# A change to a kernel

A Trainium2 kernel in raw Bass for eight cores. Each change is traced through the code before it is run; then its result is given, and at the end why.

## The inputs

From the reference program:

~~~python
D_MODEL = 1024
BATCH = 1
SEQ = 512
DEPTH = 1
CHUNK = 64
Q_BLOCK = 128
D_MIX = D_MODEL
DIFF_HEADS = 4
DIFF_QK_DIM = 64
DIFF_V_DIM = 2 * DIFF_QK_DIM
DIFF_WIDTH = DIFF_HEADS * DIFF_V_DIM
MLA_HEADS = 4
MLA_Q_RANK = 256
MLA_KV_RANK = 128
MLA_NOPE_DIM = 128
MLA_ROPE_DIM = 64
MLA_QK_DIM = MLA_NOPE_DIM + MLA_ROPE_DIM
MLA_V_DIM = 128
MLA_WIDTH = MLA_HEADS * MLA_V_DIM
ROPE_THETA = 10000.0
REL_BUCKETS = 32
REL_MAX_DIST = 128
RMS_EPS = 1e-6
NEG_INF = -1e30
COL_DIFF_Q = DIFF_HEADS * 2 * DIFF_QK_DIM
COL_DIFF_K = DIFF_HEADS * 2 * DIFF_QK_DIM
COL_DIFF_V = DIFF_WIDTH
COL_MLA_CQ = MLA_Q_RANK
COL_MLA_CKV = MLA_KV_RANK
COL_MLA_KR = MLA_ROPE_DIM
COL_GATE = D_MIX
IN_COLS = COL_DIFF_Q + COL_DIFF_K + COL_DIFF_V + COL_MLA_CQ + COL_MLA_CKV + COL_MLA_KR + COL_GATE
ML_HEADS = 4
ML_HEAD_DIM = 256
ML_W = ML_HEADS * ML_HEAD_DIM
ML_CHUNK = 64
SC_W = D_MODEL
CONV_K = 3
SB_HEADS = 16
SB_HEAD_DIM = 64
SB_W = SB_HEADS * SB_HEAD_DIM
SB_BLOCK = 128
N_BRANCH = 3
def setup_inputs(seed=0):
    out = dict(first_inputs(seed))
    for name, value in second_inputs(seed + 1).items():
        if name != "x":
            out[name + "_2"] = value
    return out
def setup_inputs(seed=0):
    import zlib
    import numpy as np
    out = dict(_drawn_inputs(seed))
    spreads = {}
    factors = {'ada_b': 3.335,
     'diff_q_norm': 8.0,
     'diff_k_norm': 6.876,
     'diff_lambda': 4.624,
     'diff_sub_norm': 2.951,
     'mla_q_a_norm': 8.0,
     'mla_kv_a_norm': 7.912,
     'mla_q_norm': 8.0,
     'mla_k_norm': 8.0,
     'ml_norm_g_2': 18.099,
     'norm_mlp_g_2': 9.589,
     'norm_final_g_2': 23.374}
    for name, (base, spread) in spreads.items():
        noise = np.random.default_rng([zlib.crc32(name.encode()), seed]).standard_normal(out[name].shape)
        drawn = base * np.exp(spread * noise) if base else spread * noise
        out[name] = __import__('jax').numpy.asarray(drawn.astype(out[name].dtype))
    for name, factor in factors.items():
        out[name] = (out[name] * factor).astype(out[name].dtype)
    return out
~~~

## The kernel

This version passes the check below. Parts that the changes do not touch are left out, as marked.

~~~python
import math
from contextlib import ExitStack
import numpy as np
import concourse.bass as bass
from concourse import mybir
F32 = mybir.dt.float32
F32R = mybir.dt.float32r
BF16 = mybir.dt.bfloat16
I32 = mybir.dt.int32
ALU = mybir.AluOpType
ACT = mybir.ActivationFunctionType
AX = mybir.AxisListType.X
P = 128
SEQ = 512
D = 1024
TT = SEQ // P
KT = D // P
HK = 4
CH = 512
N_CORES = 8
OWN = SEQ // N_CORES
OWN0 = SEQ - OWN
# ... lines 23 to 25 left out
SPLIT = 2
# ... lines 27 to 35 left out
N_BIAS, EARLY_BIAS, MID_BIAS = SEQ // 32, 5, 11
# ... lines 37 to 54 left out
def shape_constants():
# ... lines 56 to 59 left out
    for j, (_, b) in enumerate(STEPS):
# ... lines 61 to 72 left out
def core_constants(core):
    at = np.arange(SEQ)
# ... lines 75 to 80 left out
    return {
        "k_mask": mask.reshape(P, 2 * TT * OWN),
        "k_rows": np.broadcast_to(rows.reshape(1, 2 * SEQ), (MLH, 2 * SEQ)),
    }, np.tile(past[OWN0 - HALO:OWN0].astype(np.float32), P // HALO).reshape(P, 1)
def build_program(nc, A):
    ctx = ExitStack()
    with ctx:
        build(nc, A, ctx)
# ... lines 89 to 100 left out
def chunk_plan(A):
# ... lines 102 to 105 left out
    add("latent", A["w_in"], 1536, "T", "act", ncols=448)
    for i in range(3):
        add("qkv"[i], A["w_in"], CH * i, "T", "act")
    for i in range(2):
        add("gate", A["w_in"], 1984 + CH * i, "T", "act")
    for i in range(2):
        add("out1", A["w_out"], CH * i, "T", "dve", reverse=True, tiles=TT - 1)
    for i in range(2):
        add("sbk", A["w_in_2"], SB_COL + D + CH * i, "F", "act")
    for i in range(2):
        add("sbv", A["w_in_2"], SB_COL + 2 * D + CH * i, "T", "act")
    h, freed = 0, {"act": 0, "dve": 0}
    for c in plan:
        c["first"], h = h, h + c["halves"]
        c["end"] = h
# ... lines 121 to 127 left out
IF_COL = 4 * D
N_PIECES = 4
PIECE_K = KT // N_PIECES
def group_plan(A):
    w2 = A["w_in_2"]
# ... lines 133 to 136 left out
    groups = [wide("mlq", w2, ML_COL), wide("sbq", w2, SB_COL), wide("wkT", A["w_kT"], 0), wide("mlo", w2, ML_COL + 3 * D),
              wide("scc", w2, SC_COL + D), wide("scu", w2, SC_COL + 2 * D), wide("scb", w2, SC_COL)]
    groups += [wide("gsc", w2, GATE_COL + D), wide("gml", w2, GATE_COL), wide("gsb", w2, GATE_COL + 2 * D),
               wide("psc", A["w_sc_proj"], 0), wide("mlv", w2, ML_COL + 2 * D), wide("pml", A["w_ml_proj"], 0),
               wide("psb", A["w_sb_proj"], 0), wide("out2", A["w_out_2"], 0)]
    up = [wide(f"up{g}", A["w_up"], GRP * g) for g in range(4)]
    down = [wide(f"down{g}", A["w_down"], 0, GRP * g) for g in range(4)]
    return groups + [up[0], up[1], down[0], up[2], down[1], up[3], down[2], down[3]]
def build(nc, A, ctx):
    top = [(nc.sbuf_base + 31) // 32 * 32]
    def at(name, shape, dt=F32, offset=None):
        size = (int(np.prod(shape[1:])) * (2 if dt == BF16 else 4) + 31) // 32 * 32
        if offset is None:
            offset = top[0]
            top[0] += size
        assert offset + size <= nc.sbuf_usable_end, (name, offset, size)
        return nc.alloc_sbuf_tensor_at(name, shape, dt, offset=offset)
# ... lines 154 to 157 left out
            t = at(name, shape, dt, self.o)
            self.o += (int(np.prod(shape[1:])) * (2 if dt == BF16 else 4) + 31) // 32 * 32
            return t
    def sem(name):
        return ctx.enter_context(nc.semaphore(name))
    raw = [at(f"raw{i}", [P, HK * CH]) for i in range(RAW)]
    w_hi_at = top[0]
    w_hi = [at(f"w_hi{i}", [P, HK, CH], F32R) for i in range(SPLIT)]
    w_lo = [at(f"w_lo{i}", [P, HK, CH], F32R) for i in range(SPLIT)]
    cols = at("cols", [P, N_COLS + P + 8])
    ident, four = cols[:, N_COLS:N_COLS + P], cols[0:4, N_COLS + P:]
    tri = at("tri", [P, P], F32R)
    neg_ones = at("neg_ones", [P, P], F32R)
    ones = at("ones", [P, P])
    neg_half = at("neg_half", [P, 64])
    stat = at("stat", [P, 64])
    rstd = at("rstd", [P, 64])
    mod = at("mod", [P, 24])
    scale_cols = at("scale_cols", [P, 8])
    neg_lam = at("neg_lam", [P, 1])
    sub_cols = at("sub_cols", [P, 1])
    rstd_x = at("rstd_x", [P, TT])
# ... lines 180 to 186 stand in the diff
    X = at("residual", [P, TT, D])
    S1 = top[0]
    g1 = at("g1", [P, TT, D], F32, S0)
    r = Region(S0)
    wuq, wuk, wuv = r("wuq", [P, 2, 768]), r("wuk", [P, 512]), r("wuv", [P, 512])
    latT = r("latT", [P, 3, SEQ])
    r = Region(S1)
    cosb, sinb = r("cos", [P, TT, 32]), r("sin", [P, TT, 32])
    keys_at = r.o
    keys, lim_c = r("keys", [P, SEQ]), r("lim_c", [P, TT])
    pro = r.o
    dv, vm = r("dv", [P, TT, 512]), r("vm", [P, TT, 512])
    dq_at = r.o
    dq, dk = r("dq", [P, TT, 512]), r("dk", [P, TT, 512])
    mixed = at("mixed", [P, TT, D], F32, dq_at)
    qm_at = r.o
    qm, km = r("qm", [P, TT, 4, MQK]), r("km", [P, TT, 4, MQK])
    h1_at = r.o
    H1h, H1l = r("h1_hi", [P, KT, SEQ], F32R), r("h1_lo", [P, KT, SEQ], F32R)
    sq_m = at("sq_m", [P, 8, MQK], F32, r.o)
    latent = r("latent", [P, TT, 448])
    rt = [r(f"rt{i}", [P, TT, 32]) for i in range(4)]
# ... lines 209 to 211 left out
    places = r("places", [P, SEQ + P + TT], I32)
    keys_i, thr_i, pos_i = places[:, 0:SEQ], places[:, SEQ:SEQ + P], places[:, SEQ + P:]
    begin, later = r("early", [P, N_EARLY]), r("later", [P, N_LATER])
    lev, place, relb = begin[:, 0:P], begin[:, P:P + 4], begin[:, P + 4:]
    tri_in, lam_row, freq = later[:, 0:P], later[:, P:P + 256], later[:, P + 256:]
    d4 = r("d4", [P, 4])
    wb, wb_part = r("wb", [P, 2, 32]), r("wb_part", [P, 3, 2, 32], BF16)
    lim_i = r("lim_i", [P, P], I32)
    thr, lim = r("thr", [P, P]), r("lim", [P, P])
    steps = r("steps", [P, STEP_RING, SEQ], BF16)
    bias_out = r("bias_out", [P, BIAS_RING, SEQ])
    lam_t = r("lam_t", [P, 128])
    lim_ci = r("lim_ci", [P, TT], I32)
    pos_f = r("pos_f", [P, TT])
    ang, turns, turns2, red = (r(n, [P, TT * 32]) for n in ("ang", "turns", "turns2", "red"))
    sq_scr = r("sq_scr", [P, D])
    c_pad = r("c_pad", [P, 8, 32])
    mod_row = r("mod_row", [P, 2 * D])
    assert r.o <= h1_at
    tmp_n1 = at("tmp_n1", [P, 5, SEQ], F32, h1_at + 2 * KT * SEQ * 4)
    r = Region(qm_at)
    bias = r("bias", [P, 4, SEQ])
# ... lines 234 to 240 stand in the diff
    nmax, sums, rsum = r("nmax", [P, 4]), r("sums", [P, 4]), r("rsum", [P, 4])
    nmax2, sums2, rsum2 = r("nmax2", [P, 4]), r("sums2", [P, 4]), r("rsum2", [P, 4])
    mask, ATM, gate_sum = r("mask", [P, TT, SEQ]), r("ATM", [P, 2, 4, P]), r("gate_sum", [P, D])
    LM = [r(f"LM{i}", [P, SEQ]) for i in range(3)] + [at("LM3", [P, SEQ], F32, keys_at)]
    r = Region(qm_at)
    PAST = SEQ - P
    M1h, M1l = r("m1_hi", [P, KT, PAST], F32R), r("m1_lo", [P, KT, PAST], F32R)
    assert r.o <= h1_at
    sq2_at = r.o
    r = Region(S1)
    Hh, Hl = r("h_hi", [P, KT, SEQ], F32R), r("h_lo", [P, KT, SEQ], F32R)
    post = r.o
    r = Region(post)
    sbk, sbv = r("sbk", [P, KT, SEQ]), r("sbv", [P, TT, D])
    rows_at = r.o
    m1_own = at("m1_own", [P, KT, P], F32, rows_at)
    gif = r("gif", [36, SEQ])
    gf, gx, gF, gM = (r(n, [MLH, SEQ]) for n in ("gf", "gx", "gF", "gM"))
    rows = Region(rows_at)
    gates = [rows(f"sig_{n}", [P, CH]) for n in ("sc", "ml", "sb")]
    conv_at = rows.o
    sc_c, sc_zT = rows("sc_c", [P, CH]), rows("sc_zT", [P, CH])
    assert rows.o <= r.o
    sc_halo = at("sc_halo", [P, GRP * HALO // P], F32, conv_at)
    conv_a, conv_b = (at(f"conv_{n}", [P, KT, OWN], F32, conv_at + 2048 * i) for i, n in enumerate("ab"))
    gf_at = Region(rows_at + 4 * SEQ)
    m_diag, em, em2 = gf_at("m_diag", [MLH, MLH * OWN]), gf_at("em", [MLH, OWN]), gf_at("em2", [MLH, 2 * OWN])
    assert gf_at.o <= rows_at + 8 * SEQ
# ... lines 269 to 286 left out
    vrow = at("vrow", [MLH, 2, SEQ], F32, rows_at - 8 * SEQ)
    r1 = Region(qt_at)
    r1.o += 4 * D
    gate_row, otmp = r1("gate_row", [P, D]), r1("otmp", [P, 2, CH])
    diag = r1("diag", [P, TT, P])
    sq2 = at("sq2", [P, D], F32, sq2_at)
    assert sq2_at + 4 * D <= rows_at
# ... lines 294 to 298 left out
    u_ml, uT_ml = r("u_ml", [P, 2, D]), r("uT_ml", [P, KT, 2, P])
# ... lines 300 to 307 left out
    r = Region(w_hi_at)
# ... lines 309 to 320 left out
    bank = [psum[:, i, :] for i in range(8)]
    bias_d = nc.dram_tensor("bias_scratch", [16, P, SEQ], F32).ap()
    plan, groups = chunk_plan(A), group_plan(A)
    N_HALVES = plan[-1]["end"]
# ... lines 325 to 333 left out
    b_end = sum(c["halves"] for c in plan[:6])
    e_end = plan[7]["end"]
# ... lines 336 to 342 left out
    for h, count in zip(range(e_end + SPLIT, N_HALVES + SPLIT), (4, 4, 4, 4, 4, 8, 6, 2)):
# ... lines 344 to 348 left out
    fill_of = {f: n for n, f in enumerate(fills)}
    slot_buf, slot_from = list(raw), [0] * RAW
    def slots(name, offset, *from_pieces):
        count = len(from_pieces)
        for i, piece in enumerate(from_pieces):
# ... lines 354 to 356 left out
    W_LO = slots("w_lo", w_hi_at + 8192 * SPLIT, piece_at["mlv"], piece_at["mlv"] + 3)
# ... lines 358 to 364 left out
    W_HI = slots("w_hi", w_hi_at, piece_at["up1"] + 3, piece_at["down0"])
# ... lines 366 to 383 left out
    B = chunks("latent", "q", "k", "v", "gate", "gate")
# ... lines 385 to 387 left out
    for i, c in enumerate(plan):
        c["banks"] = [4 * (i % 2) + j for j in range(4)]
        c["prev"] = plan[i - 2] if i >= 2 else None
    for i, c in enumerate(KV):
# ... lines 392 to 406 left out
    late_loaded = sem("late_loaded")
    act_line, dve_line, pool_line = sem("act_line"), sem("dve_line"), sem("pool_line")
    MOD_BANKS = (0, 1, 4, 5)
    MOD_COLS_BANK = (0, 0, 4, 4)
    MIXED_ORDER, MIXED_BANK = (0, 1, 2, 4, 5, 6, 7, 3), (0, 1, 2, 5, 4, 5, 6, 7)
    H1_BANK = (4, 5, 6, 7, 6, 7, 5, 4)
    H_BANK = (4, 5, 6, 7, 0, 1, 2, 3)
    def bias_of(i):
        return (bias_first if i < 4 else bias)[:, i % 4, :]
    def bias_bank(m):
        return bank[2 + m % 2 if m < EARLY_BIAS else 6 + m % 2 if m < MID_BIAS else 3]
    N_IN = 3
    def by_pool(st):
        return st % 8 == 5
    def steps_before(m):
        pool = sum(by_pool(st) for st in range(BIAS_GROUPS * m))
        return BIAS_GROUPS * m - pool, pool
    block = ctx.enter_context(nc.Block())
    def bc(ap, n, w):
        return ap.rearrange("p (n o) -> p n o", o=1).broadcast_to([P, n, w])
    def col(name, i=0, n=1):
        return cols[:, COL[name] + i:COL[name] + i + n]
# ... lines 429 to 441 stand in the diff
            S[name] = sem(name)
        return S[name]
    own_norms = []
    @block.sync
    def _(sp):
        def load(dst, src, signal):
            sp.dma_start(dst, src).then_inc(signal, 16)
        load(places[:, :], A["places"], inputs_loaded)
        load(begin[:, :], A["early"], inputs_loaded)
        by_half = [(c, i) for c in plan for i in range(c["halves"])]
        for n, (what, a) in enumerate(fills):
            slot = fill_slot[n]
            early = what == "piece" and a < N_PIECES
            prev = fills[prev_fill[n]] if prev_fill[n] is not None else None
            first = prev is None or slot >= RAW and (prev[0] == "ada" or prev[0] == "piece" and prev[1] < N_PIECES)
            if not first:
                last_what, last_a = prev
                sp.wait_ge({"ada": ada_done, "half": lo_ready, "piece": pieces_used}[last_what], last_a + 1)
                if last_what == "half" and b_end <= last_a < e_end:
                    sp.wait_ge(s("own_out"), 1)
            elif early and slot not in H_END:
                sp.wait_ge(s("d_o"), 16)
# ... lines 464 to 489 left out
            if what == "ada":
                r0, c0 = HK * P * (ADA_ORDER[a] % 2), CH * (ADA_ORDER[a] // 2)
                w, src, k = CH, A["ada_w"][r0:r0 + HK * P, c0:c0 + CH].rearrange("(k p) n -> p k n", p=P), HK
# ... lines 493 to 501 left out
        for a in range(2):
            sp.dma_start(A["out"][:, CH * a:CH * a + CH], fin[OWN * a:OWN * a + OWN, :]).then_inc(s("out_stored"), 16)
# ... lines 504 to 506 left out
    def _(pool):
        line = Line(pool, pool_line)
        lo_n = [b_end]
        def lo_upto(n):
            while lo_n[0] < min(n, N_HALVES):
                h = lo_n[0]
                w = ncols_of[h]
                pool.wait_ge(hi_ready, h + 1)
                if h == B[-1]["end"]:
                    pool.wait_ge(s("d_max"), 8)
                pool.tensor_tensor(w_lo[h % SPLIT][:, :, 0:w],
                                   slot_buf[fill_slot[fill_of["half", h]]][:, 0:HK * w].rearrange("p (k n) -> p k n", k=HK),
                                   w_hi[h % SPLIT][:, :, 0:w].bitcast(F32), ALU.subtract).then_inc(lo_ready, 1)
                lo_n[0] += 1
# ... lines 521 to 526 left out
        pool.memset(neg_half[:, :], -0.5).then_inc(s("pool_set"), 1)
        pool.wait_ge(s("pool_set"), 1)
        pool.memset(ones[:, :], 1.0).then_inc(s("pool_set"), 1)
        pool.memset(c_pad[:, :, :], 0.0).then_inc(s("pool_set"), 1)
# ... lines 531 to 546 left out
        pool.wait_ge(half_done, B[-1]["end"])
        for t in range(TT):
            ins = pool.tensor_scalar(mask[:, t, :], keys[:, :], lim_c[:, t:t + 1], -NEG, ALU.is_ge, ALU.mult)
        ins.then_inc(s("pool_set"), 1)
        for a in range(N_SS, N_ADA):
            n = fill_of["ada", a]
            pool.wait_ge(*loaded(n))
            w = slot_buf[fill_slot[n]][:, :].rearrange("p (k n) -> p k n", k=HK)
            c0 = CH * ((a - N_SS) // 2)
            acc = gate_sum[:, c0:c0 + CH]
            for k in range(HK):
                line.mark(pool.tensor_scalar(w[:, k, :], w[:, k, :], c_act[:, HK * (a % 2) + k:HK * (a % 2) + k + 1],
                                             None, ALU.mult))
            line.settle()
            for k in range(HK):
                if a % 2 == 0 and k == 0:
                    continue
                in0 = w[:, 0, :] if a % 2 == 0 and k == 1 else acc
                last = pool.tensor_tensor(acc, in0, w[:, k, :], ALU.add)
                if k < HK - 1:
                    line.then(last)
            last.then_inc(ada_done, 1)
# ... lines 569 to 577 stand in the diff
        rsqrt(1, 1)
        lo_upto(E[-1]["end"] + 1)
        rsqrt(1, 2)
        lo_upto(N_HALVES)
        rsqrt(2)
        for _ in range(2):
            rsqrt(1)
            own_norms.append(rs[0])
    @block.tensor
    def _(pe):
        def gemm(c, xh, xl, ready=None, before_bank=None, bank_done=None):
            if c["prev"] is not None:
                pe.wait_ge(freed[c["prev"]["reader"]], c["prev"]["free_at"])
            kind, w = c["kind"], c["ncols"]
            for i in range(c["halves"]):
                h = c["first"] + i
                pe.wait_ge(lo_ready, h + 1)
                wh, wl = w_hi[h % SPLIT], w_lo[h % SPLIT]
                for j in range(c["tiles"] if kind == "T" else w // P):
                    out = bank[c["banks"][j]][:, 0:w] if kind == "T" else bank[c["banks"][j]][:, :]
                    if before_bank is not None:
                        before_bank(i, j)
                    for k in range(HK):
                        kk = (c["halves"] - 1 - i if c["reverse"] else i) * HK + k
                        if j == 0 and ready is not None:
                            pe.wait_ge(ready[0], ready[1] + kk + 1)
                        for a, (ww, xx) in enumerate(((wh, xh), (wh, xl), (wl, xh))):
                            if kind == "T":
                                lhs, rhs = xx[:, kk, j * P:(j + 1) * P], ww[:, k, 0:w]
                            else:
                                lhs, rhs = ww[:, k, j * P:(j + 1) * P], xx[:, kk, :]
                            last = pe.matmul(out, lhs, rhs, start=(i == 0 and k == 0 and a == 0),
                                             stop=(i == c["halves"] - 1 and k == HK - 1 and a == 2))
                    if bank_done is not None and i == c["halves"] - 1 and j < c["tiles"] - 1:
# ... lines 612 to 695 left out
        def latent_transposes():
            pe.wait_ge(freed["act"], B[0]["free_at"])
# ... lines 698 to 734 left out
        def beside_queries(i, j):
            if (i, j) == (0, 1):
                pe.wait_ge(freed["act"], B[0]["free_at"])
# ... lines 738 to 743 left out
        def beside_keys(i, j):
            if j == 2:
                latent_products(i, 1, B[1])
            elif (i, j) == (0, 3):
                pe.wait_ge(s("bias_evacuated"), N_BIAS)
        gemm(B[0], H1h, H1l, ready=(s("h1_lo"), 0), before_bank=beside_latents)
        gemm(B[1], H1h, H1l, before_bank=beside_queries)
        pe.wait_ge(s("latT_ready"), 3)
        gemm(B[2], H1h, H1l, before_bank=beside_keys)
        pe.wait_ge(s("lat_out"), 2)
        gemm(B[3], H1h, H1l, before_bank=lambda i, j: j == 2 and latent_products(2 + i, 0, B[2]))
        pe.wait_ge(s("lat_out"), 4)
        gemm(B[4], H1h, H1l)
        gemm(B[5], H1h, H1l)
        pe.wait_ge(freed["act"], B[4]["free_at"])
        def transposed_out(n):
            sem_, count = evacuated(n)
            pe.wait_ge(s(sem_), count)
        for f, (src, ready) in enumerate(((dq, 2), (dk, 3))):
            pe.wait_ge(s("normed"), ready)
            for n in range(4 * f, 4 * f + 4):
                transposed(src, n % 4, bank[TRD_BANK[n]]).then_inc(s("trd"), 1)
            pe.wait_ge(freed["act"], B[5]["free_at"])
        def latents_transposed(src, pe_src, n0):
            for f in range(6):
                n = n0 + f
                transposed_out(n - 6)
                for t in range(TT):
                    x = src[:, t, f, 0:P] if f < 4 else pe_src[:, t, P * (f - 4):P * (f - 3)]
                    last = pe.transpose(bank[TRD_BANK[n]][:, t * P:(t + 1) * P], x, ident[:, :])
                last.then_inc(s("trd"), 1)
        def diff_logits(i):
# ... lines 776 to 784 stand in the diff
                pe.wait_ge(s("m_max"), i - 1)
            pe.matmul(bank[4 + i % 2][:, :], qnT[:, h, t * P:(t + 1) * P], knT[:, h, :], start=True, stop=False)
            if i % 2:
                for j in (i - 1, i):
                    h, t = latent_item(j)
                    r0 = 64 * (h % 2)
                    pe.matmul(bank[4 + j % 2][:, :], qpT[r0:r0 + 64, h // 2, t * P:(t + 1) * P], kpT[r0:r0 + 64, h // 2, :],
                              start=False, stop=True).then_inc(s("m_qk"), 1)
        def weights_transposed(kind, j):
            out = item_bank(kind)
            pe.wait_ge(s("d_w" if kind == "d" else "m_exp"), j + 1)
            if j >= 1:
                pe.wait_ge(s(kind + "_o"), j)
            src = AM[:, j % 2, :] if kind == "d" else LM[j % 4][:, :]
            for kt in range(4):
                last = pe.transpose(out[:, kt * P:(kt + 1) * P], src[:, kt * P:(kt + 1) * P], ident[:, :])
            last.then_inc(s(kind + "_tr"), 1)
        def values_product(kind, j):
            pe.wait_ge(s(kind + "_at"), j + 1)
            h = j // 4 if kind == "d" else latent_item(j)[0]
            for kt in range(4):
                at_, v = ((AT, dv) if kind == "d" else (ATM, vm))
                last = pe.matmul(item_bank(kind)[:, 0:P], at_[:, j % 2, kt, :], v[:, kt, h * P:(h + 1) * P],
# ... lines 808 to 844 left out
        for a in range(2):
            if a == 1:
                pe.wait_ge(s("pool_set"), 5)
# ... lines 848 to 855 left out
            for n, k in enumerate(MIXED_ORDER[:-1]):
# ... lines 857 to 863 left out
        def own(k):
            return h_own[:, k, OWN0 - (SEQ - P):]
# ... lines 866 to 870 left out
        def own_product(name, x, b, start=True, stop=True, mid=None):
            for i in range(N_PIECES):
                own_piece(name, i, x, b, halves, start, stop)
                if mid is not None and i == 1:
# ... lines 875 to 880 left out
        def own_piece(name, i, x, b, moving=halves, start=True, stop=True, done=1):
            w = piece_of(name, i)
            for k in range(PIECE_K):
                for a, m in enumerate(moving(w, k)):
                    out = bank[b][OWN * a:OWN * a + OWN, :]
                    if moving is by_head:
# ... lines 887 to 938 left out
        def key_weights(h):
            w = piece_of("wkT", h)
            for j in range(2):
                for a, m in enumerate(halves(w, j)):
# ... lines 943 to 1040 left out
        for t in range(TT):
            n = 0
            for k in range(KT):
                for xx, qq in ((Hh, qth), (Hl, qth), (Hh, qtl)):
                    last = pe.matmul(bank[4 + t // 2][:, 256 * (t % 2):256 * (t % 2) + 256], xx[:, k, t * P:(t + 1) * P],
                                     qq[:, k, :], start=(n == 0 and t % 2 == 0), stop=(n == 3 * KT - 1),
# ... lines 1047 to 1224 left out
    def _(act):
        line = Line(act, act_line)
        def wait_chunk(c):
            act.wait_ge(half_done, c["end"])
        def weights_hi(h):
            w, fill = ncols_of[h], fill_of["half", h]
            act.wait_ge(*loaded(fill))
            if h >= SPLIT:
                act.wait_ge(half_done, h - SPLIT + 1)
            act.activation(w_hi[h % SPLIT][:, :, 0:w], slot_buf[fill_slot[fill]][:, 0:HK * w].rearrange("p (k n) -> p k n", k=HK),
                           ACT.Copy).then_inc(hi_ready, 1)
        def evac(c, j, dst, func=ACT.Copy, scale=1.0, src=None):
            b = bank[c["banks"][j]][:, 0:c["ncols"]] if src is None else src
# ... lines 1238 to 1241 left out
        def norm_hi(dst, done, hi_sem, scales, order=range(KT), banks=range(KT), own=None):
            for f in order:
                act.wait_ge(done[f // 4], f % 4 + 1)
                ins = act.activation(dst[:, f, 0:PAST], bank[banks[f]][:, 0:PAST], ACT.Copy, scale=scales(f))
                if own is not None:
# ... lines 1247 to 1254 left out
        act.dma_start(cols[:, :], A["cols"]).then_inc(inputs_loaded, 16)
        for t in range(TT):
            act.dma_start(X[:, t, :], A["x"][t * P:(t + 1) * P, :]).then_inc(s(f"tile_loaded{t}"), 16)
        act.dma_start(later[:, :], A["later"]).then_inc(s("later_loaded"), 16)
        act.wait_ge(inputs_loaded, 16 * N_IN)
        line.then(act.activation(c_act[:, :], col("c", 0, 8), ACT.Silu))
        act.wait_ge(s("pool_set"), 3)
# ... lines 1262 to 1300 left out
        act.dma_start(wuq[:, :, :], A["w_uq"].rearrange("(k p) n -> p k n", p=P)).then_inc(late_loaded, 16)
        act.dma_start(wuk[:, :], A["w_uk"]).then_inc(late_loaded, 16)
        act.dma_start(wuv[:, :], A["w_uv"]).then_inc(late_loaded, 16)
# ... lines 1304 to 1318 left out
        for c in B:
            if c["name"] == "gate" and c["end"] < b_end:
                weights_hi(c["end"])
            if c["name"] == "q":
                weights_hi(3)
                for m in range(MID_BIAS, N_BIAS):
                    if m == MID_BIAS + 4:
                        weights_hi(c["end"])
                    bias_rows(m)
                for i in range(BIAS_RING):
                    act.wait_ge(s(f"bias_stored{i}"), 16 * (N_BIAS // BIAS_RING))
                act.wait_ge(s("angles"), 1)
                act.activation(sinb[:, :, :], red[:, :].rearrange("p (t n) -> p t n", n=32), ACT.Sin)
                act.activation(cosb[:, :, :], ang[:, :].rearrange("p (t n) -> p t n", n=32), ACT.Sin).then_inc(s("angles"), 1)
                for f in range(3):
                    act.wait_ge(s("trl"), f + 1)
                    act.activation(latT[:, f, :], bank[f][:, :], ACT.Copy,
                                   scale=col("qa", f) if f < 2 else col("kva")).then_inc(s("latT_ready"), 1)
            elif c["name"] == "k":
                products_out(0, 1)
                weights_hi(c["end"])
                products_out(1, 1)
            elif c["name"] == "v":
                products_out(2, 0)
                weights_hi(c["end"])
                products_out(3, 0)
                act.wait_ge(s("ms_ready"), 4)
# ... lines 1346 to 1355 stand in the diff
                elif c["name"] == "latent":
                    evac(c, t, latent[:, t, :])
                else:
                    o = (c["col"] - 1984)
                    evac(c, t, g1[:, t, o:o + CH], func=ACT.Silu)
            if c is not B[0] and c["end"] + 1 < b_end:
                weights_hi(c["end"] + 1)
        for n in range(20):
            if n not in DVE_TRD:
                act.wait_ge(s("trd"), n + 1)
                act.activation(transposed_to[n], bank[TRD_BANK[n]][:, :], ACT.Copy, scale=transposed_gain[n]
                               ).then_inc(s("trd_by_act"), 1)
        act.wait_ge(s("lam"), 1)
        act.activation(lam[:, 2:4], lam[:, 0:2], ACT.Exp).then_inc(s("lam"), 1)
        def exps(kind, i):
            n_maps = 2 if kind == "d" else 1
            for c in range(n_maps):
                n = 2 * (i % 2) + c if kind == "d" else i % 4
                P_, m_, s_ = ((LP[:, i % 2, c, :], nmax, sums) if kind == "d" else (LM[i % 4][:, :], nmax2, sums2))
                act.wait_ge(s(kind + "_max"), n_maps * i + c + 1)
                act.activation(P_, P_, ACT.Exp, bias=m_[:, n:n + 1], scale=-1.0, accum_out=s_[:, n:n + 1]).then_inc(s(kind + "_exp"), 1)
        def weights_out(kind, j):
# ... lines 1378 to 1410 left out
        act.dma_start(X[:, TT - 1, :], A["x"][(TT - 1) * P:TT * P, :]).then_inc(s("x_own_again"), 16)
        act.dma_start(X[:, 0:TT - 1, :], A["x"][0:(TT - 1) * P, :].rearrange("(t p) d -> p t d", p=P)).then_inc(s("x_again"), 16)
# ... lines 1413 to 1431 left out
        act.dma_start(wif[:, :, :], A["w_in_2"][:, IF_COL:IF_COL + 8].rearrange("(k p) n -> p k n", p=P)
                      ).then_inc(s("late_consts"), 16)
        act.dma_start(own_mask[:, :, :, :].rearrange("p a t n -> p (a t n)"), A["k_mask"]).then_inc(s("late_consts"), 16)
        act.dma_start(fold[:, :], A["fold"]).then_inc(s("late_consts"), 16)
        act.dma_start(vrow[:, :, :].rearrange("h a n -> h (a n)"), A["k_rows"]).then_inc(s("late_consts"), 16)
# ... lines 1437 to 1482 left out
        act.dma_start(x_own[OWN:P, :], X[OWN:P, TT - 1, CH:D]).then_inc(s("x_own"), 16)
# ... lines 1484 to 1540 left out
        for a in range(2):
            act.dma_start(g_row[OWN * a:OWN * a + OWN, :], A["g_final"][:, CH * a:CH * a + CH].broadcast_to([OWN, CH])
# ... lines 1543 to 1561 left out
        for g in range(4):
            up_out(g)
            up_by_feature(g)
        own_squares(1)
        act.wait_ge(s("g_loaded"), 32)
    @block.vector
    def _(dve):
        line = Line(dve, dve_line)
        hi_n, lo_n = [b_end], [0]
        def lo_upto(n):
            while lo_n[0] < n:
                h = lo_n[0]
                w = ncols_of[h]
                dve.wait_ge(hi_ready, h + 1)
                dve.tensor_tensor(w_lo[h % SPLIT][:, :, 0:w],
                                  slot_buf[fill_slot[fill_of["half", h]]][:, 0:HK * w].rearrange("p (k n) -> p k n", k=HK),
                                  w_hi[h % SPLIT][:, :, 0:w].bitcast(F32), ALU.subtract).then_inc(lo_ready, 1)
                lo_n[0] += 1
        def hi_upto(n):
            while hi_n[0] < min(n, N_HALVES):
                h = hi_n[0]
                w = ncols_of[h]
# ... lines 1584 to 1591 stand in the diff
        def wait_chunk(c):
            hi_upto(c["end"] + SPLIT)
            dve.wait_ge(half_done, c["end"])
        rs = [0]
        def rsqrt():
            rs[0] += 1
            dve.wait_ge(s("rstd_ready"), rs[0])
        def norm_lo(dst, hi, hi_sem, lo_sem, scales, order=range(KT), banks=range(KT), n0=0):
            for n, f in enumerate(order):
                dve.wait_ge(hi_sem, n0 + n + 1)
                dve.scalar_tensor_tensor(dst[:, f, 0:PAST], bank[banks[f]][:, 0:PAST], scales(f), hi[:, f, 0:PAST].bitcast(F32),
                                         ALU.mult, ALU.subtract).then_inc(lo_sem, 1)
        def row_mean(t):
            dve.wait_ge(s("sq_row"), (t + 1) % TT + 1)
            dve.tensor_scalar(stat[:, t:t + 1], stat[:, t:t + 1], 1.0 / D, EPS, ALU.mult, ALU.add
                              ).then_inc(s("ms_ready"), 1)
        def row_diag(t):
            rsqrt()
            dve.tensor_scalar(diag[:, t, :], ident[:, :], rstd[:, t:t + 1], None, ALU.mult).then_inc(s("diag_ready"), 1)
        dve.wait_ge(inputs_loaded, 16 * N_IN)
        line.mark(dve.tensor_copy(keys[:, :], keys_i[:, :]))
        line.mark(dve.tensor_copy(thr[:, :], thr_i[:, :]))
        line.mark(dve.tensor_scalar(lim_i[:, :], thr_i[:, :], 63, None, ALU.bitwise_or))
        line.mark(dve.tensor_scalar(sub_cols[:, :], col("sub"), 1.0 - LAM_INIT, None, ALU.mult))
        for i, (gain, width) in enumerate((("dq", DQK), ("mqn", MQK), ("mqp", MQK))):
# ... lines 1617 to 1632 left out
        for part in range(3):
            ins = dve.tensor_copy(wb_part[:, part, :, :], wb[:, :, :])
            if part < 2:
                line.then(ins)
                line.then(dve.tensor_tensor(wb[:, :, :], wb[:, :, :], wb_part[:, part, :, :], ALU.subtract))
# ... lines 1638 to 1647 left out
        dve.tensor_scalar(stat[:, 0:4], stat[:, 0:4], 1.0 / D, EPS, ALU.mult, ALU.add).then_inc(s("ms_ready"), 1)
# ... lines 1649 to 1661 left out
        def feature_rows_lo(f):
# ... lines 1663 to 1667 left out
            dve.tensor_tensor(H1l[:, f, :], full, H1h[:, f, :].bitcast(F32), ALU.subtract).then_inc(s("h1_lo"), 1)
            if f % 2 == 0:
                dve.wait_ge(s("h1_lo"), f + 1)
        lo_upto(1)
# ... lines 1672 to 1675 left out
        lo_upto(2)
# ... lines 1677 to 1680 left out
        lo_upto(3)
        dve_steps(88, 104)
        lo_upto(4)
# ... lines 1684 to 1702 left out
        def rope(x1, x2):
# ... lines 1704 to 1708 left out
            line.mark(dve.tensor_tensor(x1, rt[0][:, :, :], rt[1][:, :, :], ALU.subtract))
            line.mark(dve.tensor_tensor(x2, rt[2][:, :, :], rt[3][:, :, :], ALU.add))
            line.settle()
        dve.wait_ge(freed["act"], B[0]["free_at"])
# ... lines 1713 to 1724 left out
        lo_upto(5)
# ... lines 1726 to 1737 left out
        for tn in (turns, turns2):
            line.then(dve.tensor_scalar(tn[:, :], tn[:, :], BIG, None, ALU.add))
            line.then(dve.tensor_scalar(tn[:, :], tn[:, :], BIG, None, ALU.subtract))
# ... lines 1741 to 1751 left out
        lo_upto(6)
# ... lines 1753 to 1755 left out
        dve.wait_ge(freed["act"], B[1]["free_at"])
# ... lines 1757 to 1759 left out
        lo_upto(7)
        rsqrt()
        dve.tensor_tensor(dq3, dq3, bc(rstd[:, 0:32], 32, DQK), ALU.mult).then_inc(s("normed"), 1)
        lo_upto(8)
        dve.wait_ge(freed["act"], B[2]["free_at"])
# ... lines 1765 to 1768 left out
        lo_upto(9)
        rsqrt()
        dve.tensor_tensor(dk3, dk3, bc(rstd[:, 32:64], 32, DQK), ALU.mult).then_inc(s("normed"), 1)
        lo_upto(10)
        dve.wait_ge(s("lat_out"), 4)
        for h in range(4):
            rope(qm[:, :, h, P:P + 32], qm[:, :, h, P + 32:MQK])
            line.mark(dve.tensor_copy(km[:, :, h, P:MQK], latent[:, :, 384:448]))
        line.settle()
        lo_upto(11)
        qm3, km3 = (x[:, :, :, :].rearrange("p t h e -> p (t h) e") for x in (qm, km))
        squares_of(qm3[:, 0:8, :], sq_m[:, :, :], 0)
        squares_of(qm3[:, 8:16, :], sq_m[:, :, :], 8)
        mean_squares(0, 16, MQK)
        lo_upto(12)
        squares_of(km3[:, 0:8, :], sq_m[:, :, :], 16)
        squares_of(km3[:, 8:16, :], sq_m[:, :, :], 24)
        mean_squares(16, 16, MQK)
        for x3, pe_, a in ((qm3, qpe, 0), (km3, kpe, 16)):
            rsqrt()
            line.mark(dve.tensor_tensor(pe_[:, :, :].rearrange("p t (h e) -> p (t h) e", e=MQK - P), x3[:, :, P:MQK],
                                        bc(rstd[:, a:a + 16], 16, MQK - P), ALU.mult))
            line.then(dve.tensor_tensor(x3[:, :, 0:P], x3[:, :, 0:P], bc(rstd[:, a:a + 16], 16, P), ALU.mult))
# ... lines 1792 to 1798 stand in the diff
        transposes_out(0, 14)
        def diff_maxima(i):
            dve.wait_ge(s(f"tile_loaded{i % 4}"), 16 * (i // 4 + 2))
            for c in range(2):
                dve.wait_ge(s("d_qk"), 2 * i + c + 1)
                n = 2 * (i % 2) + c
                dve.tensor_tensor_reduce(LP[:, i % 2, c, :], bank[n][:, :], bias_of(i), 1.0, -NEG, ALU.add, ALU.min,
                                         nmax[:, n:n + 1]).then_inc(s("d_max"), 1)
        def latent_maxima(i):
            if i == 0:
                dve.wait_ge(s("pool_set"), 4)
            dve.wait_ge(s("m_qk"), i + 1)
            if i >= 4:
                dve.wait_ge(s("m_tr"), i - 3)
            dve.tensor_tensor_reduce(LM[i % 4][:, :], bank[4 + i % 2][:, :], mask[:, latent_item(i)[1], :], 1.0, -NEG, ALU.add, ALU.min,
                                     nmax2[:, i % 4:i % 4 + 1]).then_inc(s("m_max"), 1)
        def diff_weights(j):
            if j == 0:
                dve.wait_ge(s("lam"), 2)
                line.then(dve.tensor_tensor(neg_lam[:, :], lam[:, 3:4], lam[:, 2:3], ALU.subtract))
                line.then(dve.tensor_scalar(neg_lam[:, :], neg_lam[:, :], LAM_INIT, None, ALU.subtract))
            n = 2 * (j % 2)
            dve.wait_ge(s("d_exp"), 2 * j + 2)
# ... lines 1822 to 1851 left out
                line.mark(latent_part(h))
            rsqrt()
            for t in range(TT):
                line.mark(dve.scalar_tensor_tensor(mixed[:, t, hs], mixed[:, t, hs], rstd[:, 4 * h + t:4 * h + t + 1],
                                                   g1[:, t, hs], ALU.mult, ALU.mult))
            line.settle()
            dve.engine_nop().then_inc(s("mixed_ready"), 1)
        def mixed_lo(a, b):
            norm_lo(M1l, M1h, s("m1_hi"), s("m1_lo"), lambda f: sub_cols[:, 0:1] if f < 4 else 1.0, MIXED_ORDER[a:b],
                    MIXED_BANK, a)
        diff_maxima(0)
        transposes_out(14, 20)
        for i in range(17):
            if 0 < i < 16:
                diff_maxima(i)
            if i >= 1:
                diff_weights(i - 1)
            if i >= 1:
                latent_maxima(i - 1)
            if i >= 2:
                latent_sum(i - 2)
            if i >= 7 and i % 4 == 3:
# ... lines 1874 to 1886 stand in the diff
            line.mark(dve.tensor_copy(gate_row[:, CH * i:CH * i + CH], bank[GATE_BANK[i]][:, :]))
        line.settle()
        dve.engine_nop().then_inc(s("gate_row"), 1)
        def residual_add(t, a, b):
            cs = slice(CH * a, CH * a + CH)
            o = (t + a) % 2 if t == TT - 1 else (t + 1) % 2
            line.then(dve.tensor_tensor(otmp[:, o, :], bank[b][:, :], gate_row[:, cs], ALU.mult))
            return dve.tensor_tensor(X[:, t, cs], X[:, t, cs], otmp[:, o, :], ALU.add)
        dve.wait_ge(s("own_out"), 1)
        dve.wait_ge(s("x_own_again"), 16)
        line.mark(residual_add(TT - 1, 0, 3))
        residual_add(TT - 1, 1, 7).then_inc(s("x_row"), 1)
        row_mean(TT - 1)
        row_diag(TT - 1)
        dve.memset(sbq[:, :, :], 0.0).then_inc(s("sbq_zero"), 1)
        line.mark(dve.memset(wifh[:, :, :].bitcast(F32), 0.0))
        line.mark(dve.memset(wifl[:, :, :].bitcast(F32), 0.0))
        line.settle()
        hi_upto(E[0]["end"] + 1)
        dve.wait_ge(half_done, E[0]["end"])
        dve.wait_ge(s("x_again"), 16)
        for t in range(TT - 1):
            ins = residual_add(t, 0, E[0]["banks"][t])
        ins.then_inc(freed["dve"], 1)
        hi_upto(E[1]["end"])
# ... lines 1912 to 1914 left out
        dve.tensor_tensor(Hl[:, :, PAST:], h_own[:, :, :], Hh[:, :, PAST:].bitcast(F32), ALU.subtract).then_inc(s("own_split"), 1)
        for t in range(TT - 1):
            dve.wait_ge(*((s("out1_rows"), t + 1) if t < TT - 2 else (half_done, E[1]["end"])))
            residual_add(t, 1, E[1]["banks"][t]).then_inc(s("x_row"), 1)
            if t == TT - 3:
# ... lines 1920 to 1923 left out
                hi_upto(E[1]["end"] + 1)
# ... lines 1925 to 1928 left out
        hi_upto(E[1]["end"] + SPLIT)
# ... lines 1930 to 1934 left out
        for a in range(2):
            ins = dve.tensor_tensor(wifl[:, :, 32 * a:32 * a + 4], wif[:, :, 4 * a:4 * a + 4],
                                    wifh[:, :, 32 * a:32 * a + 4].bitcast(F32), ALU.subtract)
        ins.then_inc(s("wif_ready"), 1)
        def key_weights_lo(h):
            dve.wait_ge(s("qt_hi"), h + 1)
            hs = slice(OWN * h, OWN * h + OWN)
            dve.tensor_tensor(by_feature(qtl[:, :, hs]), both_halves(TR[h % 2]), by_feature(qth[:, :, hs].bitcast(F32)),
                              ALU.subtract).then_inc(s("qt_lo"), 1)
# ... lines 1944 to 1949 left out
        hi_upto(KV[1]["first"] + 1)
# ... lines 1951 to 1953 left out
        line.then(dve.scalar_tensor_tensor(gf[:, :], gf[:, :], 0.0, gx[:, :], ALU.min, ALU.subtract))
# ... lines 1955 to 1957 left out
        line.then(dve.tensor_tensor(gif[0:MLH, :], gif[0:MLH, :], gF[:, :], ALU.subtract))
# ... lines 1959 to 1971 left out
        hi_upto(KV[1]["end"])
# ... lines 1973 to 1978 left out
        for t in range(TT):
            line.mark(dve.tensor_tensor(by_head(d_ml[:, t, :]), bc(gcol[:, MLH * t:MLH * t + MLH], MLH, OWN),
                                        by_head(cols_bank[:, 256:512]), ALU.subtract))
        line.settle()
        dve.tensor_scalar(d_ml[:, :, :], d_ml[:, :, :], 0.0, None, ALU.min).then_inc(s("ml_stages"), 1)
        hi_upto(KV[2]["end"])
# ... lines 1985 to 1996 left out
        hi_upto(KV[3]["first"] + 1)
# ... lines 1998 to 2009 left out
        hi_upto(N_HALVES)
# ... lines 2011 to 2062 left out
        def sb_softplus(u):
# ... lines 2064 to 2070 left out
            dve.tensor_tensor(tiles_of(u, sp_l), f, hi.bitcast(F32), ALU.subtract).then_inc(s("sp_split"), 1)
        def sb_weights(u):
            dve.wait_ge(s("sb_exp"), u + 1)
            for n, t in enumerate(SB_UNITS[u][1]):
# ... lines 2075 to 2129 left out
        def own_mean(n):
            dve.wait_ge(s("row_folded"), n + 1)
            dve.tensor_scalar(stat[:, 0:1], bank[TR[0]][:, 0:1], 1.0 / D, EPS, ALU.mult, ALU.add).then_inc(s("ms_ready"), 1)
# ... lines 2133 to 2149 left out
def kernel(x, c, positions, rel_bias, ada_w, ada_b, norm_g, w_in, diff_q_norm, diff_k_norm, diff_lambda,
# ... lines 2151 to 2167 left out
    shared = {
        "ada_w": f(ada_w)[0], "w_in": f(w_in)[0],
        "w_uq": f(w_uq)[0], "w_uk": f(w_uk)[0], "w_uv": f(w_uv)[0], "w_out": f(w_out)[0], "w_in_2": f(w_in_2)[0],
        "w_kT": f(w_in_2)[0][:, ML_COL + D:ML_COL + 2 * D].T,
        "w_ml_proj": f(w_ml_proj_2)[0], "w_sc_proj": f(w_sc_proj_2)[0], "w_sb_proj": f(w_sb_proj_2)[0],
        "w_out_2": f(w_out_2)[0], "w_up": f(w_up_2)[0], "w_down": f(w_down_2)[0],
        "g_final": f(norm_final_g_2).reshape(1, D), "gate_b": f(ada_b).reshape(1, 3 * D)[:, 2 * D:],
# ... lines 2175 to 2183 left out
    for core in range(N_CORES):
        order = (np.arange(SEQ) + OWN * (core + 1)) % SEQ
        pos = f(positions).reshape(SEQ)[order]
# ... lines 2187 to 2197 left out
        places = np.concatenate([np.broadcast_to(pos.reshape(1, SEQ), (P, SEQ)), np.repeat(pos.reshape(P, 4).T, P // 4, axis=0),
# ... lines 2199 to 2202 left out
    A = {n[3:]: nc.dram_tensor(n, a.shape, mybir.dt.from_np(a.dtype), kind="ExternalInput").ap()
         for n, a in in_maps[0].items()}
    A["out"] = nc.dram_tensor("out_x", (OWN, D), F32, kind="ExternalOutput").ap()
    build_program(nc, A)
    r = run_bass_kernel_spmd(nc, in_maps, core_ids=list(range(N_CORES)))
    return np.concatenate([r.results[core]["out_x"] for core in range(N_CORES)]).reshape(1, SEQ, D)
~~~

## The check

Each version is built for the chip and then run in the instruction-level simulator with its race detector on. The run must end, and the outputs must be finite and agree with the reference within bounds. A version can fail by a data race, a semaphore race, a deadlock, NaN or inf, wrong values, a read of memory that it has not written, or a refusal by the build. The simulator fills memory that was never written with NaN and refuses most reads of bytes that still belong to an earlier tile.

## Change 1, to the kernel above

~~~diff
--- before.py
+++ after.py
@@ -180,7 +180,7 @@
     c_act = at("c_act", [P, 8])
     lam = at("lam", [P, 4])
     q_gain = at("q_gain", [P, 3])
-    gate_b = at("gate_b", [1, D], F32, w_hi_at)
+    gate_b = at("gate_b", [1, D], F32, w_hi_at + 8192 * (2 * SPLIT - 1))
     pe_at = top[0]
     qpe, kpe = at("qpe", [P, TT, 256]), at("kpe", [P, TT, 256])
     S0 = top[0]
@@ -234,7 +234,8 @@
     LP, AM, AT = r("LP", [P, 2, 2, SEQ]), r("AM", [P, 2, SEQ]), r("AT", [P, 2, 4, P])
     bias_first = at("bias_first", [P, 4, SEQ], F32, w_hi_at + 8192 * SPLIT)
     r = Region(h1_at)
-    qT, kT = r("qT", [P, 4, SEQ]), r("kT", [P, 4, SEQ])
+    qT, kT = r("qT", [P, 4, SEQ], F32R), r("kT", [P, 4, SEQ], F32R)
+    qTl, kTl = (at(n, [P, 4, SEQ], F32R, w_hi_at + 8192 * i) for i, n in enumerate(("qT_lo", "kT_lo")))
     qnT, knT = r("qnT", [P, 4, SEQ]), r("knT", [P, 4, SEQ])
     qpT, kpT = r("qpT", [P, 2, SEQ]), r("kpT", [P, 2, SEQ])
     sq_o = r("sq_o", [P, TT, P])
@@ -429,13 +430,14 @@
     transposed_to = ([qT[:, f, :] for f in range(4)] + [kT[:, f, :] for f in range(4)]
                      + [qnT[:, f, :] for f in range(4)] + [qpT[:, f, :] for f in range(2)]
                      + [knT[:, f, :] for f in range(4)] + [kpT[:, f, :] for f in range(2)])
+    transposed_lo = [qTl[:, f, :] for f in range(4)] + [kTl[:, f, :] for f in range(4)]
     transposed_gain = ([q_gain[:, 0:1]] * 4 + [col("dk")] * 4 + [q_gain[:, 1:2]] * 4 + [q_gain[:, 2:3]] * 2 + [col("mkn")] * 4
                        + [col("mkp")] * 2)
     TRD_BANK = (*range(8), *range(2, 8), *range(2, 8))
-    DVE_TRD = (0, 1, 2, 4, 6, 8, 10, 12, 16, 18)
+    N_SPLIT_TRD, DVE_TRD = 8, (8, 10, 12, 16, 18)
     def evacuated(n):
-        mine = n in DVE_TRD
-        return "trd_by_dve" if mine else "trd_by_act", sum((m in DVE_TRD) == mine for m in range(n + 1))
+        mine = n < N_SPLIT_TRD or n in DVE_TRD
+        return "trd_by_dve" if mine else "trd_by_act", sum(m < N_SPLIT_TRD or (m in DVE_TRD) == mine for m in range(n + 1))
     S = {}
     def s(name):
         if name not in S:
@@ -569,9 +571,9 @@
             pool.wait_ge(ada_done, a + 1)
         pool.wait_ge(s("gate_b_loaded"), 16)
         pool.tensor_tensor(gate_sum[0:1, :], gate_sum[0:1, :], gate_b[:, :], ALU.add).then_inc(s("pool_set"), 1)
-        lo_upto(B[-1]["end"] + 2)
         for h in range(4):
             rsqrt(4, 4 * h)
+        lo_upto(B[-1]["end"] + 2)
         rsqrt(1, TT - 1)
         lo_upto(E[-1]["end"])
         rsqrt(1, 0)
@@ -776,9 +778,12 @@
             h, t = divmod(i, 4)
             if i >= 2:
                 pe.wait_ge(s("d_max"), 2 * (i - 1))
-            for c in range(2):
-                pe.matmul(bank[2 * (i % 2) + c][:, :], qT[64 * c:64 * c + 64, h, t * P:(t + 1) * P],
-                          kT[64 * c:64 * c + 64, h, :], start=True, stop=True).then_inc(s("d_qk"), 1)
+            for a, (qq, kk) in enumerate(((qT, kT), (qT, kTl), (qTl, kT))):
+                for c in range(2):
+                    last = pe.matmul(bank[2 * (i % 2) + c][:, :], qq[64 * c:64 * c + 64, h, t * P:(t + 1) * P],
+                                     kk[64 * c:64 * c + 64, h, :], start=(a == 0), stop=(a == 2))
+                    if a == 2:
+                        last.then_inc(s("d_qk"), 1)
         def latent_logits(i):
             h, t = latent_item(i)
             if i >= 2:
@@ -1346,10 +1351,11 @@
             if c is B[-1]:
                 act.wait_ge(half_done, c["end"] - 1)
                 act.wait_ge(lo_ready, c["end"])
-                act.dma_start(gate_b[:, :], A["gate_b"]).then_inc(s("gate_b_loaded"), 16)
                 for i in range(4):
                     load_bias(i)
             wait_chunk(c)
+            if c is B[-1]:
+                act.dma_start(gate_b[:, :], A["gate_b"]).then_inc(s("gate_b_loaded"), 16)
             for t in range(4):
                 if c["name"] in "qkv":
                     evac(c, t, {"q": dq, "k": dk, "v": dv}[c["name"]][:, t, :])
@@ -1584,8 +1590,6 @@
                 fill = fill_of["half", h]
                 dve.wait_ge(*loaded(fill))
                 dve.wait_ge(half_done, h - SPLIT + 1)
-                if h == B[-1]["end"]:
-                    dve.wait_ge(s("pool_set"), 5)
                 dve.tensor_copy(w_hi[h % SPLIT][:, :, 0:w],
                                 slot_buf[fill_slot[fill]][:, 0:HK * w].rearrange("p (k n) -> p k n", k=HK)).then_inc(hi_ready, 1)
                 hi_n[0] += 1
@@ -1792,7 +1796,11 @@
             dve.engine_nop().then_inc(s("normed"), 1)
         def transposes_out(a, b):
             for n in range(a, b):
-                if n in DVE_TRD:
+                if n < N_SPLIT_TRD:
+                    dve.wait_ge(s("trd_by_act"), n + 1)
+                    dve.scalar_tensor_tensor(transposed_lo[n], bank[TRD_BANK[n]][:, :], transposed_gain[n],
+                                             transposed_to[n].bitcast(F32), ALU.mult, ALU.subtract).then_inc(s("trd_by_dve"), 1)
+                elif n in DVE_TRD:
                     dve.wait_ge(s("trd"), n + 1)
                     dve.tensor_scalar(transposed_to[n], bank[TRD_BANK[n]][:, :], transposed_gain[n], None, ALU.mult
                                       ).then_inc(s("trd_by_dve"), 1)
@@ -1874,13 +1882,12 @@
                 head_squares(i // 4 - 1)
             if i in HEAD_GATED_AT:
                 head_gated(HEAD_GATED_AT.index(i))
-            if i in (9, 10):
-                hi_upto(B[-1]["end"] + i - 8)
         latent_sum(15)
         dve.wait_ge(s("m_o"), 16)
         for h in (2, 3):
             latent_part(h).then_inc(s("mixed_ready"), 1)
         head_gated(3)
+        hi_upto(B[-1]["end"] + SPLIT)
         mixed_lo(KT - 1, KT)
         dve.wait_ge(s("gate_mm"), 1)
         for i in range(2):
~~~

### Trace

1. The diff in order.
 - `gate_b` moves from `w_hi_at` (w_hi[0]) to `w_hi_at + 8192 * 3` (w_lo[1]).
 - `qT`, `kT` become F32R. New `qTl`, `kTl` lie at w_hi_at and w_hi_at + 8192.
 - New `transposed_lo`, `N_SPLIT_TRD = 8`, `DVE_TRD = (8, 10, 12, 16, 18)`; `evacuated` is rewritten for semaphores trd_by_dve and trd_by_act.
 - Pool: `lo_upto(14)` moves behind the four `rsqrt(4, 4 * h)`.
 - PE: `diff_logits` makes three products per map, banks 2*(i%2)+c, d_qk on the third.
 - ACT: the gate_b load moves behind `wait_chunk(c)`.
 - DVE: the `pool_set` 5 wait leaves `hi_upto`; `transposes_out` gains the low parts; `hi_upto` at i = 9, 10 becomes `hi_upto(B[-1]["end"] + SPLIT)` after `head_gated(3)`.

2. Addresses. A w_hi or w_lo buffer is [P, 4, 512] of 4 bytes, 8192 bytes per partition. With SPLIT = 2, w_hi[0], w_hi[1], w_lo[0], w_lo[1] start at 0, 8192, 16384, 24576 past w_hi_at. `qTl` fills w_hi[0] exactly, `kTl` w_hi[1], `bias_first` w_lo[0]; `gate_b` takes 4096 bytes of w_lo[1]. Nothing overlaps, and qT/kT keep their size, so no other offset moves.

3. Can the new low parts overwrite weights still in use? B holds six chunks of two halves, so b_end = 12 and w_hi[0], w_hi[1] last hold halves 10 and 11. DVE writes `transposed_lo[0]` after `trd_by_act` >= 1. ACT makes that increment after its B loop, hence after `wait_chunk(B[-1])`, half_done >= 12. The PE reads are over. DVE's own reads of w_hi in `lo_upto(12)` stand earlier on its strict FIFO queue and their results were needed for half_done 12. No writer of w_hi other than DVE remains.

4. Can the next weights overwrite qTl or kTl too soon? `hi_upto(14)` writes w_hi[0] with half 12 and w_hi[1] with half 13. Before it, `diff_maxima(15)` waited for d_qk >= 32. The last matmul of item 15 that reads either low buffer is a = 2, c = 1, which carries increment 32. The Trainium skill's TensorE page states that matmuls start and end in program order, so the a = 1 reads of kTl are over too. Had the old i = 9 call remained, item 10 onward would have lost its operands; it is removed.

5. gate_b in w_lo[1]. Half 11 was its last user, and the load now follows half_done >= 12. The reader is Pool's add after `gate_b_loaded` 16. The next writer is Pool's half 13 in `lo_upto(14)`. Is that write ordered after the add by more than queue order? The add stands before the four rsqrts; DVE's `head_gated(3)` waits for the fourth; `hi_upto(14)` follows and raises hi_ready; Pool's half 13 waits for hi_ready >= 14. The chain covers it. The removed `pool_set` 5 wait guarded gate_b in w_hi[0], which no longer holds it.

6. bias_first in w_lo[0]. Half 12 keeps `pool.wait_ge(s("d_max"), 8)`, and items 0 to 3 give 2 * 4 = 8 increments. Unchanged and sufficient.

7. Counts in `evacuated`. ACT increments for n = 0..7, then 9, 11, 13, 14, 15, 17, 19. DVE increments for 0..7, then 8, 10, 12, 16, 18. For n = 2 the result is (trd_by_dve, 3); n = 7 gives 8; n = 8 gives (trd_by_dve, 9); n = 9 gives (trd_by_act, 9), that is eight plus n = 9; n = 13 gives (trd_by_act, 11): eight plus 9, 11, 13. All agree with the increments. DVE's wait `trd_by_act >= n + 1` for n < 8 also agrees, as ACT handles 0..7 in order.

8. PSUM banks. For n < 8 ACT reads bank n, then DVE reads the same bank after ACT's completion, so the two reads never coincide. PE rewrites bank 2 with n = 8 after `transposed_out(2)`, trd_by_dve 3, which implies both reads. At n = 13, bank 7, it waits for trd_by_dve 8. That also covers qT, kT and both low buffers for anything behind it. Where diff_logits(0) stands against this is in left-out lines; DVE takes item 0 after `transposes_out(0, 14)`, and the owners of n >= 8 are unchanged.

9. Could the transposes deadlock? ACT n = 9 needs PE's ninth latent transpose, which needs trd_by_dve 4, which needs only trd_by_act 4. DVE n = 8 needs trd 9, PE needing trd_by_dve 3. The last, n = 19, needs evacuation 13 by ACT. Every dependence points to a lower n. `diff_maxima(0)` between the two calls blocks no item that the tail transposes need, since n = 14..19 wait only for 8..13.

10. Could the later weight conversion deadlock? DVE's `head_gated` calls wait for four rsqrts. Pool reaches them directly now; with lo_upto(14) still in front it would wait for hi_ready 13, which DVE raises only after head_gated(3). The move removes that cycle. Pool's add needs gate_b_loaded, which ACT issues after half_done 12, and Pool had waited for that value anyway. `rsqrt(1, TT - 1)` serves `row_mean(TT - 1)`, later than hi_upto(14) on DVE. SP's fills behind halves 12 and 13 wait for lo_ready later than before, but the fills replacing those halves also wait for `own_out`, and DVE passes `hi_upto` before its own wait on own_out. Raw data of halves 12, 13 was available by i = 9 under the old order, so hi_upto needs no new load.

11. Operand legality. `scalar_tensor_tensor` takes one PSUM tensor, one SBUF tensor and a [P, 1] scalar, output F32R in SBUF, the form `norm_lo` uses. It computes bank * gain − high, the residue of what ACT rounded. The matmuls take F32R on both sides, K = 64 at start partition 0 or 64, N = 512, one bank. c = 0 and c = 1 use different row groups and different banks.

12. Accumulation and values. Item 0, c = 0: start at a = 0 on bank 0, add at a = 1, stop at a = 2; c = 1 does so in bank 1, so neither start clears the other's bits. The sum is qh·kh + qh·kl + ql·kh, the split used in `gemm`; only the low-by-low term is dropped. Item 2 reuses banks 0, 1 after d_max >= 2, both of item 0.

13. Weighing. The riskiest new access is the low parts in w_hi, closed before by half_done 12 and after by d_qk 32. The Pool cycle is closed by the moved line. The remaining doubt is the unprinted place of diff_logits(0). The forecast is that the run ends with correct outputs.

Verdict before the run: it passes the check (chance of passing: 82 in 100).

### Result

The version passed the check. It also gave the right result on a Trainium2 chip.

## Why change 1 passed

A near version deadlocked:

~~~text
DeadlockException: Deadlock detected!
simulate(): machine quiescent with 14 timeline(s) still parked — deadlock:
  Core 0: DVE waits for PL, PL waits for DVE.
  Core 0: DVE is stuck at I-5718 (TensorScalarPtr, kernel.py:1863): rstd_ready (Sem155) is 6 and must be >= 7. PL I-623 (TensorTensor, kernel.py:527) would add 1, but comes 3 instructions after I-618, where PL is stuck; 10 more instructions would add to it.
  Core 0: PL is stuck at I-618 (EventSemaphore, just before kernel.py:519): hi_ready (Sem124) is 12 and must be >= 13. DVE I-5856 (TensorCopy, kernel.py:1593) would add 1, but comes 94 instructions after I-5718, where DVE is stuck; 11 more instructions would add to it.
[cut]
~~~

From that version to this one:

~~~diff
--- before.py
+++ after.py
@@ -572,7 +572,7 @@
         pool.wait_ge(s("gate_b_loaded"), 16)
         pool.tensor_tensor(gate_sum[0:1, :], gate_sum[0:1, :], gate_b[:, :], ALU.add).then_inc(s("pool_set"), 1)
-        lo_upto(B[-1]["end"] + 2)
         for h in range(4):
             rsqrt(4, 4 * h)
+        lo_upto(B[-1]["end"] + 2)
         rsqrt(1, TT - 1)
         lo_upto(E[-1]["end"])
~~~

The place most easily broken is Pool's order between `lo_upto(B[-1]["end"] + 2)` and the four `rsqrt(4, 4 * h)`. `qTl` and `kTl` now occupy w_hi, so DVE's conversion of halves 12 and 13 must follow the last logits and stands in `hi_upto(B[-1]["end"] + SPLIT)`, after `head_gated(3)`. The `head_gated` calls need Pool's rsqrts. Pool's subtraction of half 12 needs `hi_ready` 13, from that later DVE copy.

The near version kept the subtractions first, and the message prints the cycle: PL at I-618 has `hi_ready` 12 and needs 13; DVE at I-5718 has `rstd_ready` 6 and needs 7. Each increment stands behind the other engine's wait. The rule, from the code and the message, is that a queue parked on a wait cannot reach its later increment. The moved line puts the rsqrts first.

In the kernel before the change, DVE made the two conversions at `if i in (9, 10):`. Likely that preceded the first `head_gated`; `HEAD_GATED_AT` is not printed.

The new storage also holds: the low parts follow `half_done` 12, and `diff_maxima(15)` waits for `d_qk` 32 before DVE overwrites them.

The trace in hindsight. Step 10 decided it: it found the cycle that the near version's message later printed.

Step 3, "No writer of w_hi other than DVE remains", is too wide: `W_HI = slots("w_hi", w_hi_at, piece_at["up1"] + 3, piece_at["down0"])` gives that space to later loads on the sync queue. Halves 12 and 13 are still DVE's.

Step 9, "PE's ninth latent transpose", is wrong: n = 9 is the second latent transpose and the tenth overall; its wait for `trd_by_dve` 4 is right.

Step 8 left the place of `diff_logits(0)` open. The result shows no detected conflict there; the order itself stays unprinted. Step 10 also rested on partly left-out bodies of `head_gated` and `rsqrt`. Its "available by i = 9" is shown for half 12 only: the old `hi_upto(B[-1]["end"] + i - 8)` took half 13 at i = 10. The conclusion that no new load is needed still stands.

To carry over. When a buffer's reuse pushes one engine's conversion behind its waits on a second engine, check that the second engine makes the increments for those waits before its own wait for that conversion.
